# A change to a kernel

A Trainium2 kernel in raw Bass for eight cores. Each change is traced through the code before it is run; then its result is given, and at the end why.

## The inputs

From the reference program:

~~~python
D_MODEL = 1024
BATCH = 1
SEQ = 512
DEPTH = 2
ATT_HEADS = 8
ATT_KV_HEADS = 2
HEAD_DIM = 64
WINDOW = 128
ROT_DIM = HEAD_DIM // 4
ROPE_THETA = 500000.0
SGU_GROUPS = 8
SGU_GROUP_DIM = 64
CHUNK = 128
CONV_WIDTH = 3
CONV_DIM = D_MODEL
D_FF = 2816
PLE_DIM = 256
N_EVEN = (DEPTH + 1) // 2
N_ODD = DEPTH // 2
ALPHA = (2 * DEPTH) ** 0.25
BETA = (8 * DEPTH) ** -0.25
LN_EPS = 1e-5
Q_W = ATT_HEADS * HEAD_DIM
KV_W = ATT_KV_HEADS * HEAD_DIM
SGU_W = SGU_GROUPS * SGU_GROUP_DIM
AB_IN = Q_W + 2 * KV_W + 2 * SGU_W
AB_OUT = Q_W + SGU_W
kernel_name = "hybrid_gmlp_swa_shortconv_deepnorm"
_drawn_inputs = setup_inputs
def setup_inputs(seed: int = 0) -> dict:
    key = jax.random.key(seed)
    ks = jax.random.split(key, 24)
    nrm = jax.random.normal
    f32 = jnp.float32
    x = nrm(ks[0], (BATCH, SEQ, D_MODEL), f32)
    p = nrm(ks[1], (DEPTH, BATCH, SEQ, PLE_DIM), f32)
    offset = jax.random.randint(ks[2], (BATCH, 1), 0, 4096, dtype=jnp.int32)
    positions = offset + jnp.arange(SEQ, dtype=jnp.int32)[None, :]
    ln_g = 1.0 + 0.02 * nrm(ks[3], (DEPTH, 3, D_MODEL), f32)
    ln_b = 0.02 * nrm(ks[4], (DEPTH, 3, D_MODEL), f32)
    ffn_w_gate = nrm(ks[5], (DEPTH, 2, D_MODEL, D_FF), f32) * D_MODEL ** -0.5
    ffn_w_up = nrm(ks[6], (DEPTH, 2, D_MODEL, D_FF), f32) * D_MODEL ** -0.5
    ffn_w_down = nrm(ks[7], (DEPTH, 2, D_FF, D_MODEL), f32) * (D_FF ** -0.5 * BETA)
    ab_w_in = nrm(ks[8], (N_EVEN, D_MODEL, AB_IN), f32) * D_MODEL ** -0.5
    ab_sinks = nrm(ks[9], (N_EVEN, ATT_HEADS), f32)
    sgu_ln_g = 1.0 + 0.02 * nrm(ks[10], (N_EVEN, SGU_W), f32)
    sgu_ln_b = 0.02 * nrm(ks[11], (N_EVEN, SGU_W), f32)
    sgu_w_s = nrm(ks[12], (N_EVEN, SGU_GROUPS, CHUNK, CHUNK), f32) * CHUNK ** -0.5
    sgu_b_s = 1.0 + 0.1 * nrm(ks[13], (N_EVEN, SGU_GROUPS, CHUNK), f32)
    ab_w_out = nrm(ks[14], (N_EVEN, AB_OUT, D_MODEL), f32) * (AB_OUT ** -0.5 * BETA)
    sc_w_in = nrm(ks[15], (N_ODD, D_MODEL, 3 * CONV_DIM), f32) * D_MODEL ** -0.5
    sc_conv_w = nrm(ks[16], (N_ODD, CONV_WIDTH, CONV_DIM), f32) * CONV_WIDTH ** -0.5
    sc_w_out = nrm(ks[17], (N_ODD, CONV_DIM, D_MODEL), f32) * (CONV_DIM ** -0.5 * BETA)
    ple_w_proj = nrm(ks[18], (DEPTH, PLE_DIM, D_MODEL), f32) * PLE_DIM ** -0.5
    ple_w_gate = nrm(ks[19], (DEPTH, D_MODEL, D_MODEL), f32) * D_MODEL ** -0.5
    return {"x": x, "p": p, "positions": positions, "ln_g": ln_g, "ln_b": ln_b,
            "ffn_w_gate": ffn_w_gate, "ffn_w_up": ffn_w_up, "ffn_w_down": ffn_w_down,
            "ab_w_in": ab_w_in, "ab_sinks": ab_sinks, "sgu_ln_g": sgu_ln_g, "sgu_ln_b": sgu_ln_b,
            "sgu_w_s": sgu_w_s, "sgu_b_s": sgu_b_s, "ab_w_out": ab_w_out,
            "sc_w_in": sc_w_in, "sc_conv_w": sc_conv_w, "sc_w_out": sc_w_out,
            "ple_w_proj": ple_w_proj, "ple_w_gate": ple_w_gate}
def setup_inputs(seed=0):
    import zlib
    import numpy as np
    out = dict(_drawn_inputs(seed))
    spreads = {}
    factors = {'ab_sinks': 8.0, 'sgu_ln_g': 8.0, 'sgu_ln_b': 8.0, 'sgu_b_s': 3.789}
    for name, (base, spread) in spreads.items():
        noise = np.random.default_rng([zlib.crc32(name.encode()), seed]).standard_normal(out[name].shape)
        drawn = base * np.exp(spread * noise) if base else spread * noise
        out[name] = __import__('jax').numpy.asarray(drawn.astype(out[name].dtype))
    for name, factor in factors.items():
        out[name] = (out[name] * factor).astype(out[name].dtype)
    return out
~~~

## The kernel

This version passes the check below. Parts that the changes do not touch are left out, as marked.

~~~python
from contextlib import ExitStack
import concourse.bass as bass
import numpy as np
from concourse import mybir
F32 = mybir.dt.float32
F32R = mybir.dt.float32r
I32 = mybir.dt.int32
ALU = mybir.AluOpType
ACT = mybir.ActivationFunctionType
AX = mybir.AxisListType
P = 128
CORES = 8
SEQ = 512
OWN = SEQ // CORES
HALO = 2
MAIN = OWN + HALO
# ... lines 17 to 23 left out
PER = DT // QUADS
DEPTH = 2
D_FF = 2816
FT = D_FF // P
FJOBS = FT // 2
# ... lines 29 to 47 left out
def plan_slabs():
    first, n = {}, 0
    for layer in range(DEPTH):
        for half in range(2):
            for name, count in (("up", 2 * FJOBS), ("down", FT // 2)):
                first[name, layer, half] = n
                n += count
            if half == 0:
                stages = ((("q", 2), ("su", 1), ("kv", 1), ("sv", 2), ("su_rest", 1), ("mix_out", 4)) if layer == 0
                          else (("conv_in", 12), ("mix_out", 4)))
# ... lines 58 to 66 left out
    slot, after, load = [], [], []
    for n in range(n_slabs):
        at, s = min(free)
        free.remove((at, s))
        load.append(slot.count(s) + 1)
        slot.append(s)
        after.append(at)
        free.append((n + 1, s))
    return slot, after, load
def split_two_pi():
    c1 = float(np.floor(TWO_PI * 2.0 ** 9) / 2.0 ** 9)
    rest = TWO_PI - c1
    scale = 2.0 ** (11 - np.floor(np.log2(rest)))
    c2 = float(np.floor(rest * scale) / scale)
    return c1, c2, float(TWO_PI - c1 - c2)
def build_program(nc, weights, xT, pT, positions, ln_gb, sinks, sgu_gb, sgu_wT, sgu_b, conv_w,
                  consts, att_mask, sgu_mask, starts, outT):
    FIRST, N_SLABS = plan_slabs()
    GROWN_AT = FIRST["down", 0, 0] + FT // 2
    LATE_AT = FIRST["mix_out", 0] + 1
# ... lines 87 to 93 stand in the diff
    PARTS = [sum(m <= n for m in SPLIT) for n in range(N_SLABS)]
    def ring(n):
        return (PARTS[n] - 1) % RING
    def ahead(n):
        return SPLIT[min(PARTS[n] + RING, len(SPLIT)) - 1]
    ctx = ExitStack()
    with ctx:
        def sb(name, shape, dt=F32):
            return ctx.enter_context(nc.sbuf_tensor(name, shape, dt))
        def sem(name):
            return ctx.enter_context(nc.semaphore(name))
        w_hi = sb("w_hi", [P, RING, SLAB], F32R)
        w_lo, raw = [], []
        def padded(size):
            return (size + 31) // 32 * 32
        def add_slot(at):
            w_lo.append(nc.alloc_sbuf_tensor_at(f"w_lo{len(w_lo)}", [P, SLAB], F32R, offset=at))
            raw.append(nc.alloc_sbuf_tensor_at(f"raw{len(raw)}", [P, SLAB], F32, offset=at))
        def place(name, size):
# ... lines 113 to 122 left out
        first_size, main_size = padded(4 * FT * WIN), padded(4 * FT * MAIN)
        at = place("inner_space", max(2 * first_size, 2 * main_size + 4 * GROWN * SLAB) // 4)
        first_o = nc.alloc_sbuf_tensor_at("first_o", [P, FT, 2, WIN], F32R, offset=at)
        first_o_hi, first_o_lo = first_o[:, :, 0, :], first_o[:, :, 1, :]
        o_hi, o_lo = (nc.alloc_sbuf_tensor_at(f"o_{part}", [P, FT, MAIN], F32R, offset=at + i * main_size)
                      for i, part in enumerate(("hi", "lo")))
        o_pack = nc.alloc_sbuf_tensor_at("o_pack", [P, FT, 2 * OWN], F32R, offset=at)
        pack_hi, pack_lo = o_pack[:, :, 0:OWN], o_pack[:, :, OWN:2 * OWN]
# ... lines 131 to 145 left out
        for by_group in (normed, stats6, stats2, dev, shift):
            by_group["O"] = by_group["L"] = by_group["M"]
# ... lines 148 to 190 left out
        czT = sb("czT", [P, DT, HALO + MAIN])
        conv_y, conv_t = spatial["E"], spatial["M"]
        last_inner = conv_y[:, 0:2, 0:OWN]
        ple_s, ple_t = conv_c, conv_cz
        bank = [ctx.enter_context(nc.psum_tensor(f"bank{b}", [P, 512], F32)) for b in range(8)]
        loaded = [sem(f"loaded{s}") for s in range(RAW + GROWN + LATE)]
        hi_ready, lo_ready, slab_used = sem("hi_ready"), sem("lo_ready"), sem("slab_used")
# ... lines 198 to 218 left out
        low_summed, low_copied = sem("low_summed"), sem("low_copied")
# ... lines 220 to 224 left out
        for by_group in (xT_ready, x_hi_ready, x_lo_ready, var_ready, std_ready, shift_ready, normed_ready, x_turned):
            by_group["O"] = by_group["L"] = by_group["M"]
# ... lines 227 to 239 left out
        b_ready, b_turned, conv_ready, conv_hi, conv_lo = (sem(n) for n in ("b_ready", "b_turned", "conv_ready",
                                                                           "conv_hi", "conv_lo"))
# ... lines 242 to 245 left out
        TOK = {"E": EARLY, "M": MAIN, "L": MAIN, "O": OWN}
        AT = {"E": 0, "M": EARLY, "L": 0, "O": HALO}
# ... lines 248 to 250 left out
        FIRST_DOWN_BANKS, DOWN_BANKS = {"E": (4, 5), "M": (6, 7)}, {"M": (1, 3), "L": (1, 3), "O": (3, 5)}
        FIRST_X_BANKS, X_BANKS = {"E": (0, 0, 1), "M": (2, 1, 3)}, {"M": (7, 6, 2), "L": (7, 6, 2), "O": (7, 1, 2)}
        ADDED_BANKS = (7, 2)
        OUT_BANKS = ((3, 5), (3, 4))
        PLE_BANKS, GATE_BANKS = ((4, 5), (6, 4)), ((0, 6), (0, 1))
        ROWS_BANK, ROWS_AT = 3, HALF - GROUPS
        PLE_GROUP = ("L", "O")
# ... lines 258 to 261 left out
        def last_slab_of(d):
            return FIRST["down", 0, 0] + (FT * (d + 1) - 1) // BLOCKS
# ... lines 264 to 287 left out
        def x_high(k, g):
            return late_pack[:, k, 0:OWN] if g == "O" else cols(x_hi, k, g)
        def x_low(k, g):
            return late_pack[:, k, OWN:2 * OWN] if g == "O" else cols(x_lo, k, g)
# ... lines 292 to 302 left out
        def inner_places(layer, half, j):
            k = slice(2 * j, 2 * j + 2)
            if (layer, half) == PACKED_FFN:
                src = tiles(PACKED_TURN_BANK[j % 2], 2, MAIN)
                return pack_hi[:, k, :], pack_lo[:, k, :], src[:, :, HALO:MAIN]
# ... lines 308 to 311 left out
        def _(sp):
# ... lines 313 to 330 left out
            for h in range(QUADS):
                sp.wait_ge(xT_ready["M"][h], HALF_STEPS[h] * X_OF["ple", 1])
                sp.dma_start(outT[:, h * PER:(h + 1) * PER, :],
                             late_x[:, h * PER:(h + 1) * PER, HALO:MAIN]).then_inc(out_stored, 16)
# ... lines 335 to 354 left out
        def _(act):
            done, warmed = [0], [0]
            def split_to(last):
                for n in range(done[0], min(last + 1, N_SLABS)):
                    done[0] = n + 1
                    if n in DIRECT:
                        continue
                    act.wait_ge(loaded[SLOT[n]], 16 * SLOT_LOAD[n])
                    if PARTS[n] > RING:
                        act.wait_ge(slab_used, SPLIT[PARTS[n] - 1 - RING] + 1)
                    nc.scalar.activation(w_hi[:, ring(n), :], raw[SLOT[n]][:, :], ACT.Copy).then_inc(hi_ready, 1)
# ... lines 366 to 371 left out
            for h in range(QUADS):
                k = slice(h * PER, (h + 1) * PER)
                nc.scalar.activation(x_hi[:, k, :], x[:, k, :], ACT.Copy).then_inc(first_hi, 1)
            act.wait_ge(loaded[0], 16)
            for h in range(QUADS):
                for i in (2 * h, 2 * h + 1):
                    c = slice(i * PIECE, (i + 1) * PIECE)
# ... lines 379 to 381 left out
            for half, signal in enumerate((second_hi, hi_ready)):
                c = slice(half * SLAB // 2, (half + 1) * SLAB // 2)
# ... lines 384 to 397 left out
            def first_ffn():
# ... lines 399 to 402 left out
                for f in range(FT):
# ... lines 404 to 418 left out
                inner_high(FT - 1)
# ... lines 420 to 427 left out
            def ffn(layer, half):
                n0, count = FIRST["up", layer, half], FJOBS * (2 * layer + half - 1)
# ... lines 430 to 443 left out
                split_to(FIRST["down", layer, half] + 4)
                inner_high(FJOBS - 1)
                split_to(FIRST["down", layer, half] + 8)
                warm(ACT.Sqrt)
            def packed_ffn(layer, half):
                n0, count = FIRST["up", layer, half], FJOBS * (2 * layer + half - 1)
# ... lines 450 to 462 left out
                for h in range(QUADS):
                    act.wait_ge(slab_used, FIRST["ple_proj", 1] + 1)
# ... lines 465 to 475 left out
                split_to(FIRST["down", layer, half] + 4)
                inner_high(FJOBS - 1)
                split_to(FIRST["down", layer, half] + 8)
# ... lines 479 to 481 left out
                nc.scalar.activation(dev[g][0:TOK[g], 0:1], stats2[g][0:TOK[g], 1:2], ACT.Sqrt,
                                     bias=eps[0:TOK[g], 1:2]).then_inc(std_ready[g], 1)
            def normalise(g, i, h, banks):
                n = TOK[g]
                act.wait_ge(shift_ready[g], i + 1)
                nc.scalar.activation(normed[g][0:n, h * HALF:(h + 1) * HALF], sums(g, banks, h), ACT.Identity,
                                     scale=dev[g][0:n, 1:2], bias=shift[g][0:n, :]).then_inc(normed_ready[g][h], 1)
            def refresh(g, i, h, r, banks):
                act.wait_ge(x_turned[g], h + 1 if g == "E" else 3 * i + 3)
                for k in range(PER):
                    d = h * PER + k
                    ins = nc.scalar.activation(cols(x, d, g), x_tile(banks[g], d, TOK[g]), ACT.Identity,
                                               scale=gb[:, 0, i, d:d + 1], bias=gb[:, 1, i, d:d + 1])
                ins.then_inc(xT_ready[g][h], 1)
                act.wait_ge(xT_ready[g][h], r)
                nc.scalar.activation(x_high(slice(h * PER, (h + 1) * PER), g), quad(x, h, g), ACT.Copy).then_inc(x_hi_ready[g][h], 1)
            def norm(layer, which, last, banks, next_func):
                i, r = 3 * layer + which, X_OF[layer, which]
# ... lines 500 to 506 stand in the diff
                    split_to(last + (4 if which == 1 else 2))
                deviation(g, i)
                normalise(g, i, 1, banks)
                if g == "O":
                    split_to(last + 2)
                refresh(g, i, 1, r, x_banks(layer, which))
                if next_func is not None:
                    split_to(last + (4 if which == 1 or layer == 0 else 3))
                    warm(next_func)
                if (layer, which) == (0, 0):
                    split_to(last + 3)
                    deviation("E", i)
                    act.wait_ge(spatial_ready, 2)
                    for h in range(QUADS):
                        normalise("E", i, h, banks)
                    split_to(last + 4)
                    for h in range(QUADS):
                        refresh("E", i, h, r, x_banks(layer, which))
            def attention_mixer():
                kv, sv_first, su_rest, out = (FIRST[n, 0] for n in ("kv", "sv", "su_rest", "mix_out"))
                act.wait_ge(setup_ready, 5)
                for i, g in enumerate("ME"):
                    split_to(sv_first + i)
                    act.wait_ge(*((main_kv_done, 1) if g == "M" else (slab_used, kv + 1)))
                    for head in range(KV):
                        c = slice(head * HEAD_DIM, (head + 1) * HEAD_DIM)
# ... lines 533 to 539 left out
                for head in range(KV):
                    rows = slice(head * HEAD_DIM, (head + 1) * HEAD_DIM)
# ... lines 542 to 574 left out
                                         bias=shift[g][0:n, :]).then_inc(v_scaled, 1)
                scale_v(0, "E")
                scale_v(1, "M")
                act.wait_ge(pv_done, 1)
                nc.scalar.activation(att_whole, tiles(PV_BANK, 2, MAIN, 2 * MAIN), ACT.Copy).then_inc(att_ready, 1)
                nc.scalar.activation(o_hi[:, 0:2, :], tiles(PV_BANK, 2, MAIN), ACT.Copy).then_inc(attT_hi, 1)
                split_to(out + 2)
                act.wait_ge(sgu_turned, 1)
                nc.scalar.activation(inner_quad(o_hi, 1), tiles(SGUT_BANK, PER, MAIN), ACT.Copy).then_inc(sguT_hi, 1)
                split_to(out + 3)
            def conv_mixer():
                n0, out = FIRST["conv_in", 1], FIRST["mix_out", 1]
                def copy_out(dst, h, b, last, signal):
                    act.wait_ge(slab_used, last + 1)
                    nc.scalar.activation(dst[0:MAIN, h * HALF:(h + 1) * HALF], bank[b][0:MAIN, :],
                                         ACT.Copy).then_inc(signal, 1)
                def turned_product(h):
                    act.wait_ge(cz_turned, h + 1)
                    nc.scalar.activation(czT[:, h * PER:(h + 1) * PER, HALO:HALO + MAIN], tiles((7, 2)[h], PER, MAIN),
# ... lines 594 to 600 stand in the diff
                split_to(n0 + 7)
                copy_out(conv_c, 1, 3, n0 + 5, c_ready)
                turned_product(0)
                split_to(n0 + 11)
                turned_product(1)
                copy_out(conv_b, 0, 5, n0 + 9, b_ready)
                split_to(out + 1)
# ... lines 608 to 613 stand in the diff
                for h in range(QUADS):
                    split_to(n0 + 2 * h + 3)
                    act.wait_ge(slab_used, n0 + 2 * h + 2)
                    if packed:
                        nc.scalar.activation(low_rows[:, h, :], bank[GATE_BANKS[layer][h]][:, :], ACT.Copy).then_inc(gate_copied, 1)
                        act.wait_ge(gate_whole, h + 1)
                    nc.scalar.activation(ple_s[0:n, h * HALF:(h + 1) * HALF], bank[GATE_BANKS[layer][h]][0:n, :],
                                         ACT.Sigmoid).then_inc(sig_ready, 1)
                if layer < DEPTH - 1:
                    split_to(n0 + 6)
                    warm(ACT.Silu)
            for layer in range(DEPTH):
                ffn(layer, 0) if layer else first_ffn()
                norm(layer, 0, FIRST["down", layer, 0] + FT // 2 - 1, down_banks(layer, 0),
                     None)
                attention_mixer() if layer == 0 else conv_mixer()
                norm(layer, 1, FIRST["mix_out", layer] + 3, {g: OUT_BANKS[layer] for g in "LO"}, ACT.Silu)
                packed_ffn(layer, 1) if (layer, 1) == PACKED_FFN else ffn(layer, 1)
                norm(layer, 2, FIRST["down", layer, 1] + FT // 2 - 1, DOWN_BANKS, ACT.Sigmoid)
                embedding(layer)
        @block.vector
        def _(dve):
# ... lines 636 to 640 left out
            def split_to(last):
                for n in range(done[0], min(last + 1, N_SLABS)):
                    done[0] = n + 1
                    if n in DIRECT:
                        continue
                    dve.wait_ge(hi_ready, PARTS[n])
                    s = ring(n)
                    nc.vector.tensor_tensor(w_lo[SLOT[n]][:, :], raw[SLOT[n]][:, :], w_hi[:, s, :].bitcast(F32),
                                            ALU.subtract).then_inc(lo_ready, 1)
            def low(dst, whole, high, signal):
                nc.vector.tensor_tensor(dst, whole, high.bitcast(F32), ALU.subtract).then_inc(signal, 1)
            for h in range(QUADS):
                dve.wait_ge(first_hi, h + 1)
                k = slice(h * PER, (h + 1) * PER)
                low(x_lo[:, k, :], x[:, k, :], x_hi[:, k, :], first_lo)
            for h in range(QUADS):
                for i in (2 * h, 2 * h + 1):
                    c = slice(i * PIECE, (i + 1) * PIECE)
# ... lines 659 to 662 left out
                    low(w_lo[0][:, c], raw[0][:, c], w_hi[:, 0, c], head_lo if i < HEAD - 1 else lo_ready)
            for half, (split, count, signal) in enumerate(((second_hi, 1, second_lo), (hi_ready, 2, lo_ready))):
                dve.wait_ge(split, count)
                c = slice(half * SLAB // 2, (half + 1) * SLAB // 2)
                low(w_lo[1][:, c], raw[1][:, c], w_hi[:, 1, c], signal)
# ... lines 668 to 695 left out
            def parameter_parts():
                link(nc.vector.tensor_scalar(nsink[:, :], nsink[:, :], -1.0, None, ALU.mult))
                dve.wait_ge(p_hi_ready, 1)
                low(p_lo[:, :], p_raw[:, :], p_hi[:, :], p_lo_ready)
# ... lines 700 to 707 left out
            def first_ffn():
                def inner_low(f):
                    dve.wait_ge(wide_hi, f + 1)
                    low(first_o_lo[:, f, :], wide[:, f % 2, 0, :], first_o_hi[:, f, :], wide_lo)
                preparations = (angles, whole_turns, coarse_angles, reduced_angles, table_angles, parameter_parts)
                for f in range(FT):
# ... lines 714 to 729 left out
                inner_low(FT - 1)
# ... lines 731 to 737 left out
            def ffn(layer, half):
                n0, count = FIRST["up", layer, half], FJOBS * (2 * layer + half - 1)
                def inner_low(j):
                    dve.wait_ge(inner_hi, count + j + 1)
                    high, dst, src = inner_places(layer, half, j)
                    low(dst, src, high, inner_lo)
# ... lines 744 to 753 left out
                split_to(FIRST["down", layer, half] + 4)
                inner_low(FJOBS - 1)
            def packed_ffn(layer, half):
                n0, count = FIRST["up", layer, half], FJOBS * (2 * layer + half - 1)
# ... lines 758 to 764 left out
                def inner_low(j):
                    dve.wait_ge(inner_hi, count + j + 1)
                    high, dst, src = inner_places(layer, half, j)
                    low(dst, src, high, inner_lo)
# ... lines 769 to 775 left out
                split_to(FIRST["down", layer, half] + 4)
# ... lines 777 to 781 left out
                n = TOK[g]
                nc.vector.bn_aggr(stats2[g][0:n, :], stats6[g][0:n, 0:parts, :]).then_inc(signal, 1)
            def scale_and_shift(g, signal):
                n = TOK[g]
                link(nc.vector.reciprocal(dev[g][0:n, 1:2], dev[g][0:n, 0:1]))
                nc.vector.scalar_tensor_tensor(out=shift[g][0:n, :], in0=stats2[g][0:n, 0:1], scalar=-1.0,
                                               in1=dev[g][0:n, 1:2], op0=ALU.mult, op1=ALU.mult).then_inc(signal, 1)
            def pair(buf, p, g):
                return cols(buf, slice(2 * p, 2 * p + 2), g)
            def split_half(h, r, g):
                steps = PART_STEPS[h]
                dve.wait_ge(xT_ready[g][h], HALF_STEPS[h] * r)
                nc.vector.tensor_copy(quad(x_hi, h, g), quad(x, h, g)).then_inc(x_hi_ready[g][h], steps)
                dve.wait_ge(x_hi_ready[g][h], steps * r)
                nc.vector.tensor_tensor(quad(x_lo, h, g), quad(x, h, g), quad(x_hi, h, g).bitcast(F32),
                                        ALU.subtract).then_inc(x_lo_ready[g][h], steps)
            def sum_statistics(g, banks, h):
                return statistics(g, [(h, sums(g, banks, h))])
            def norm(layer, which, last, banks):
# ... lines 801 to 807 stand in the diff
                    else:
                        dve.wait_ge(*((main_summed, 1) if first else (slab_used, last + 1)))
                whole_sums(0)
                sum_statistics(g, banks, 0)
                whole_sums(1)
                link(sum_statistics(g, banks, 1))
                aggregate(g, QUADS, var_ready[g])
                dve.wait_ge(std_ready[g], i + 1)
                scale_and_shift(g, shift_ready[g])
                src = x_banks(layer, which)[g]
                def scale_tile(d):
                    return nc.vector.tensor_scalar(cols(x, d, g), x_tile(src, d, n), gb[:, 0, i, d:d + 1],
                                                   gb[:, 1, i, d:d + 1], ALU.mult, ALU.add)
                def normalise(at, size):
                    return nc.vector.tensor_scalar(normed[g][0:n, at:at + size], sums(g, banks, 0)[:, at:at + size],
                                                   stats2[g][0:n, 0:1], dev[g][0:n, 1:2], ALU.subtract, ALU.mult)
                def pair_high(p):
                    dve.wait_ge(xT_ready[g][0], 4 * r - 2 + 2 * p)
                    nc.vector.tensor_copy(x_high(slice(2 * p, 2 * p + 2), g), pair(x, p, g)).then_inc(x_hi_ready[g][0], 1)
                def pair_low(p):
                    dve.wait_ge(x_hi_ready[g][0], 2 * r - 1 + p)
                    k = slice(2 * p, 2 * p + 2)
                    low(x_low(k, g), pair(x, p, g), x_high(k, g), x_lo_ready[g][0])
                if g == "O":
                    for p in range(2):
                        normalise(p * QUARTER, QUARTER).then_inc(normed_ready[g][0], 1)
                    dve.wait_ge(x_turned[g], 3 * i + 1)
                    scale_tile(0)
                    scale_tile(1).then_inc(xT_ready[g][0], 2)
                    dve.wait_ge(x_turned[g], 3 * i + 2)
                    scale_tile(2)
                    pair_high(0)
                    scale_tile(3).then_inc(xT_ready[g][0], 2)
# ... lines 841 to 847 stand in the diff
                    for d in range(PER):
                        if d % 2 == 0:
                            dve.wait_ge(x_turned[g], 3 * i + d // 2 + 1)
                        scale_tile(d).then_inc(xT_ready[g][0], 1)
                    split_half(0, r, g)
                dve.wait_ge(x_hi_ready[g][1], r)
                k = slice(PER, DT)
                low(x_low(k, g), quad(x, 1, g), x_high(k, g), x_lo_ready[g][1])
                if first:
                    dve.wait_ge(early_summed, 1)
                    sum_statistics("E", banks, 0)
                    link(sum_statistics("E", banks, 1))
                    aggregate("E", QUADS, var_ready["E"])
                    dve.wait_ge(std_ready["E"], 1)
                    scale_and_shift("E", shift_ready["E"])
                    split_to(last + 4)
                    for h in range(QUADS):
                        dve.wait_ge(x_hi_ready["E"][h], r)
                        low(quad(x_lo, h, "E"), quad(x, h, "E"), quad(x_hi, h, "E"), x_lo_ready["E"][h])
                        if h == 0:
                            gate_rest()
                split_to(last + (4 if g == "O" and which == 1 else 3))
# ... lines 870 to 880 left out
            def attention_mixer():
                q, sv_first, su_rest, out = (FIRST[n, 0] for n in ("q", "sv", "su_rest", "mix_out"))
# ... lines 883 to 885 left out
                split_to(FIRST["kv", 0])
# ... lines 887 to 896 left out
                def mask_and_max(b):
                    h, pair = slice(2 * KV * b, 2 * KV * (b + 1)), probs[0:m, :, 2 * b:2 * b + 2, :]
# ... lines 899 to 935 left out
                u, own = su[0:m, :], mixed[0:m, :]
                nc.vector.scalar_tensor_tensor(out=own, in0=u, scalar=MIX_SCALE, in1=gain[0:m, :], op0=ALU.mult, op1=ALU.mult)
                link(nc.vector.scalar_tensor_tensor(out=u, in0=u, scalar=MIX_SCALE, in1=rest[0:m, :], op0=ALU.mult, op1=ALU.mult))
                dve.wait_ge(attT_hi, 1)
                low(o_lo[:, 0:2, :], tiles(PV_BANK, 2, MAIN), o_hi[:, 0:2, :], attT_lo)
                dve.wait_ge(mixed_done, 1)
                link(nc.vector.tensor_tensor(own, own, bank[MIX_BANK][0:m, :], ALU.mult))
                nc.vector.tensor_tensor(own, own, u, ALU.add).then_inc(sgu_ready, 1)
                split_to(out + 2)
                dve.wait_ge(sguT_hi, 1)
                low(inner_quad(o_lo, 1), tiles(SGUT_BANK, PER, MAIN), inner_quad(o_hi, 1), sguT_lo)
                split_to(out + 3)
            def conv_mixer():
                n0, out, m = FIRST["conv_in", 1], FIRST["mix_out", 1], MAIN
                def gated(h):
                    c = slice(h * HALF, (h + 1) * HALF)
                    dve.wait_ge(c_ready, h + 1)
                    dve.wait_ge(slab_used, n0 + 4 * h + 4)
                    nc.vector.scalar_tensor_tensor(out=conv_cz[0:m, c], in0=conv_c[0:m, c], scalar=started[0:m, 0:1],
                                                   in1=bank[(1, 4)[h]][0:m, :], op0=ALU.mult,
                                                   op1=ALU.mult).then_inc(cz_ready, 1)
                def convolve(h, now=range(HALO + 1)):
                    dve.wait_ge(czT_ready, h + 1)
                    k = slice(h * PER, (h + 1) * PER)
                    y, t = conv_y[:, k, :], conv_t[:, k, :]
                    for tap in now:
                        z = czT[:, k, tap:tap + MAIN]
                        w = taps[:, tap, k].unsqueeze(2).broadcast_to([P, PER, MAIN])
                        link(nc.vector.tensor_tensor(y if tap == 0 else t, z, w, ALU.mult))
                        if tap > 0:
                            link(nc.vector.tensor_tensor(y, y, t, ALU.add))
                def gate_out(h):
                    k = slice(h * PER, (h + 1) * PER)
                    y = conv_y[:, k, :]
# ... lines 970 to 978 stand in the diff
                convolve(0, (0, 1))
                split_to(n0 + 8)
                gated(1)
                split_to(n0 + 9)
                convolve(0, (2,))
                split_to(out)
                gate_out(0)
                convolve(1)
                split_to(out + 1)
                gate_out(1)
                split_to(out + 2)
            def embedding(layer):
                n0, r, g = FIRST["ple_gate", layer], X_OF["ple", layer], PLE_GROUP[layer]
                n = TOK[g]
                for h in range(QUADS):
                    c = slice(h * HALF, (h + 1) * HALF)
                    split_to(n0 + 3 + (h if g == "O" else 2 * h))
                    dve.wait_ge(sig_ready, QUADS * layer + h + 1)
                    proj = ple_t[0:n, c] if g == "O" else bank[PLE_BANKS[layer][h]][0:n, :]
# ... lines 998 to 1003 left out
            for layer in range(DEPTH):
                ffn(layer, 0) if layer else first_ffn()
                norm(layer, 0, FIRST["down", layer, 0] + FT // 2 - 1, down_banks(layer, 0))
                attention_mixer() if layer == 0 else conv_mixer()
                norm(layer, 1, FIRST["mix_out", layer] + 3, {g: OUT_BANKS[layer] for g in "LO"})
                packed_ffn(layer, 1) if (layer, 1) == PACKED_FFN else ffn(layer, 1)
                norm(layer, 2, FIRST["down", layer, 1] + FT // 2 - 1, DOWN_BANKS)
                embedding(layer)
        @block.tensor
        def _(pe):
# ... lines 1014 to 1026 left out
            def x_slab(n, s, banks, g, width=HALF, refresh=None, late=None):
                per = SLAB // width
                pe.wait_ge(lo_ready, PARTS[n])
                for kk in range(per):
                    k = s * per + kk
# ... lines 1032 to 1039 left out
                    last = three_passes(bank[banks[g]][0:TOK[g], 0:width], cols(x_hi, k, g), cols(x_lo, k, g),
                                        n, slice(kk * width, (kk + 1) * width), k == 0, k == DT - 1)
                    if late is not None and kk == 1:
# ... lines 1043 to 1053 left out
            def add_x(banks, groups, start=False):
                for g in groups:
                    for k in range(DT):
                        out = bank[banks[g][k // PER]][0:TOK[g], (k % PER) * P:(k % PER + 1) * P]
                        for part in (x_hi, x_lo):
                            nc.tensor.matmul(out, cols(part, k, g), ident_r[:, :], start=start and k % PER == 0 and part is x_hi, stop=False)
            def out_slab(n, d, slabs, banks, groups, parts, done=slab_used, start=True):
                pe.wait_ge(lo_ready, PARTS[n])
                def product(kk, h, g):
                    k, c = 2 * d + kk, slice(kk * D + h * HALF, kk * D + (h + 1) * HALF)
                    return three_passes(bank[banks[g][h]][0:TOK[g], :], *parts(k, g), n, c,
                                        start and k == 0, k == 2 * slabs - 1)
                if d < slabs - 1 or "M" not in groups:
                    for kk in range(2):
                        for g in groups:
                            for h in range(QUADS):
                                last = product(kk, h, g)
                else:
                    for h in range(QUADS):
                        for kk in range(2):
                            last = product(kk, h, "M")
# ... lines 1075 to 1078 left out
            def two_passes(out, packed, high, n, c, start, stop):
                def weights_high():
                    return nc.tensor.matmul(out[:, :], packed, w_hi[:, ring(n), c], start=start, stop=stop)
                def weights_low():
                    return nc.tensor.matmul(out[0:OWN, :], high, w_lo[SLOT[n]][:, c], start=False, stop=False)
# ... lines 1084 to 1088 left out
            def whole_x_slab(n, b):
# ... lines 1090 to 1092 left out
                for k in range(PER):
                    last = nc.tensor.matmul(bank[b][0:OWN, :], cols(x, k, "O"), raw[SLOT[n]][:, k * HALF:(k + 1) * HALF],
                                            start=False, stop=False)
                last.then_inc(slab_used, 1)
            def packed_x_slab(n, s, b, refresh=None):
                pe.wait_ge(lo_ready, PARTS[n])
                for kk in range(PER):
                    k = s * PER + kk
                    h = k // PER
                    if refresh is not None and h == 0 and k % 2 == 0:
                        pe.wait_ge(x_hi_ready["O"][h], 2 * refresh - 1 + k // 2)
                        pe.wait_ge(x_lo_ready["O"][h], 2 * refresh - 1 + k // 2)
                    elif refresh is not None and k % PER == 0:
                        pe.wait_ge(x_hi_ready["O"][h], refresh)
                        pe.wait_ge(x_lo_ready["O"][h], refresh)
                    last = two_passes(bank[b], x_pack(k), x_pack(k)[:, 0:OWN], n, slice(kk * HALF, (kk + 1) * HALF), k == 0, k == DT - 1)
# ... lines 1109 to 1117 left out
            def packed_slab(n, d, slabs, banks):
                pe.wait_ge(lo_ready, PARTS[n])
                for h in range(QUADS):
                    for kk in range(2):
                        k, c = 2 * d + kk, slice(kk * D + h * HALF, kk * D + (h + 1) * HALF)
                        last = two_passes(bank[banks[h]], o_pack[:, k, :], pack_hi[:, k, :], n, c, k == 0, k == 2 * slabs - 1)
                    if d == slabs - 1 and h == 0:
                        last.then_inc(low_summed, 1)
                last.then_inc(slab_used, 1)
            def whole_slab(n, own, banks, folded, final):
                pe.wait_ge(loaded[SLOT[n]], 16 * SLOT_LOAD[n])
                for h in range(QUADS):
                    if folded is not None:
                        pe.wait_ge(low_copied, QUADS * folded + h + 1)
                        nc.tensor.matmul(bank[banks[h]][0:OWN, :], ident_r[:, OWN:2 * OWN], low_rows[:, h, :],
                                         start=False, stop=False, skip_group_check=True)
                    for kk in range(2):
                        c = slice(kk * D + h * HALF, kk * D + (h + 1) * HALF)
                        last = nc.tensor.matmul(bank[banks[h]][0:OWN, :], own(kk), raw[SLOT[n]][:, c], start=False,
                                                stop=final and kk == 1, skip_group_check=True)
                    if final and h == 0:
                        last.then_inc(half_summed, 1)
                last.then_inc(slab_used, 1)
            def turn(out, src, n, width=P):
                return nc.tensor.transpose(out, src, ident[0:n, 0:n])
            def down(layer, half, ready, between):
                n0, banks = FIRST["down", layer, half], DOWN_BANKS
                for d in range(FT // 2):
                    ready(d)
                    out_slab(n0 + d, d, FT // 2, banks, "M", main_parts)
                    if d == 0:
                        add_x(banks, "L")
# ... lines 1150 to 1159 left out
            def first_down():
                n0 = FIRST["down", 0, 0]
                def turn_tile(d):
                    pe.wait_ge(tile_whole, d + 1)
                    h, c = d // PER, slice((d % PER) * P, (d % PER + 1) * P)
# ... lines 1165 to 1172 left out
                pe.wait_ge(wide_summed, 2 * FT - 2)
                for b in range(DT * FT):
                    d, k = divmod(b, FT)
                    n, c = n0 + b // BLOCKS, slice(b % BLOCKS * P, (b % BLOCKS + 1) * P)
# ... lines 1177 to 1188 left out
                    last = nc.tensor.matmul(out[:, 0:WIN], w_lo[SLOT[n]][:, c], first_o_hi[:, k, :], start=False, stop=k == FT - 1)
                    if k == FT - 1:
# ... lines 1191 to 1207 left out
            def first_ffn():
# ... lines 1209 to 1211 left out
                for f in range(FT):
# ... lines 1213 to 1216 left out
                    for i, b in enumerate(WIDE_BANKS[f % 2]):
                        for k in range(DT):
# ... lines 1219 to 1228 left out
                            c = slice((2 * k + i) * P, (2 * k + i + 1) * P)
# ... lines 1230 to 1235 left out
            def ffn(layer, half, refresh, late=None):
                n0, count = FIRST["up", layer, half], FJOBS * (2 * layer + half - 1)
                def turn_inner(j):
# ... lines 1239 to 1241 left out
                    for kk in range(2):
                        last = turn(bank[TURN_BANK][:, kk * MAIN:(kk + 1) * MAIN],
                                    inner[0:MAIN, j % 2, kk * P:(kk + 1) * P], MAIN)
# ... lines 1245 to 1251 left out
                down(layer, half, lambda d: pe.wait_ge(inner_lo, count + d + 1), lambda: turn_inner(FJOBS - 1))
            def packed_ffn(layer, half, refresh):
                pe.wait_ge(zero_ready, 1)
                n0, down0, count = FIRST["up", layer, half], FIRST["down", layer, half], FJOBS * (2 * layer + half - 1)
# ... lines 1256 to 1258 left out
                def turn_inner(j):
# ... lines 1260 to 1264 left out
                    for kk in range(2):
                        last = turn(bank[PACKED_TURN_BANK[j % 2]][:, kk * MAIN + HALO:(kk + 1) * MAIN],
                                    inner[0:OWN, j % 2, kk * P:(kk + 1) * P], OWN)
# ... lines 1268 to 1280 left out
                slabs = FT // 2 - 1
                for d in range(slabs):
                    pe.wait_ge(inner_lo, count + d + 1)
                    packed_slab(down0 + d, d, slabs, DOWN_BANKS["O"])
                    if d == 0:
                        make_whole(FJOBS - 1)
                        turn_inner(FJOBS - 2)
                        add_packed_x(DOWN_BANKS["O"])
# ... lines 1289 to 1291 left out
                whole_slab(down0 + slabs, lambda kk: last_inner[:, kk, :], DOWN_BANKS["O"], 1, True)
# ... lines 1293 to 1306 left out
            def norm(layer, which, between=None):
                pe.wait_ge(p_hi_ready, 1)
                keep_warm(BEFORE_TURN[layer, which])
                if (layer, which) in PACKED:
                    turn_x("O", 3 * layer + which, X_BANKS)
                    if between is not None:
                        between()
                    keep_warm(AFTER_TURN[layer, which])
                else:
                    turn_x("M", 3 * layer + which, X_BANKS, between or (lambda: keep_warm(BETWEEN_TURNS)))
            def attention_mixer():
                q, su_first, kv, sv_first, su_rest, out = (FIRST[n, 0] for n in ("q", "su", "kv", "sv", "su_rest", "mix_out"))
# ... lines 1319 to 1345 left out
                for g in range(KV):
                    pe.wait_ge(probs_ready, g + 1)
                    for j in range(QT):
                        c = slice(j * m, (j + 1) * m)
# ... lines 1350 to 1352 left out
                banks = {"M": OUT_BANKS[0]}
                pe.wait_ge(gelu_v, 2)
                add_x(banks, "M", start=True)
# ... lines 1356 to 1363 left out
                for i, g in enumerate("EM"):
                    n = TOK[g]
                    pe.wait_ge(v_scaled, i + 1)
                    for grp in range(GROUPS):
                        c = slice(grp * GROUP_DIM, (grp + 1) * GROUP_DIM)
# ... lines 1369 to 1379 left out
                for kk in range(2):
                    for h in range(QUADS):
                        last = nc.tensor.matmul(bank[OUT_BANKS[0][h]][0:m, :], att_whole[:, kk, :],
                                                raw[SLOT[out + 1]][:, kk * D + h * HALF:kk * D + (h + 1) * HALF], start=False, stop=False)
# ... lines 1384 to 1386 left out
                    out_slab(out + d, d, 4, banks, "M", main_parts, start=False)
            def conv_mixer():
                n0, out, m = FIRST["conv_in", 1], FIRST["mix_out", 1], MAIN
                def turn_cz(h):
                    pe.wait_ge(cz_ready, h + 1)
                    for k in range(PER):
                        d = h * PER + k
                        last = turn(bank[(7, 2)[h]][:, k * m:(k + 1) * m], conv_cz[0:m, d * P:(d + 1) * P], m)
                    last.then_inc(cz_turned, 1)
                def turn_b(h):
                    pe.wait_ge(b_ready, h + 1)
                    for k in range(PER):
                        d = h * PER + k
                        last = turn(bank[(0, 1)[h]][:, k * m:(k + 1) * m], conv_b[0:m, d * P:(d + 1) * P], m)
                    last.then_inc(b_turned, 1)
                x_job(n0, 0, X_OF[1, 0])
                x_job(n0 + 2, 1)
                x_job(n0 + 4, 3)
                turn_cz(0)
# ... lines 1406 to 1420 stand in the diff
                pe.wait_ge(p_lo_ready, 1)
                for kk, h in parts:
                    c = slice((layer * PLE_T + kk + 1) * MAIN - tokens, (layer * PLE_T + kk + 1) * MAIN)
                    last = three_passes(bank[PLE_BANKS[layer][h]][0:tokens, :], p_hi[:, c], p_lo[:, c], n,
                                        slice(kk * D + h * HALF, kk * D + (h + 1) * HALF), kk == 0, kk == PLE_T - 1)
                if (PLE_T - 1, QUADS - 1) in parts:
                    last.then_inc(slab_used, 1)
            def embedding(layer):
                n0, g = FIRST["ple_gate", layer], PLE_GROUP[layer]
                m = TOK[g]
                def turn_added(h):
                    pe.wait_ge(ple_ready, QUADS * layer + h + 1)
                    for k in range(PER):
                        d = h * PER + k
                        last = turn(bank[ADDED_BANKS[h]][:, k * m:(k + 1) * m], ple_t[0:m, d * P:(d + 1) * P], m)
                    last.then_inc(ple_turned, 1)
                def make_whole(h):
                    pe.wait_ge(gate_copied, h + 1)
                    add_low_rows(GATE_BANKS[layer][h], h, gate_whole)
                if g == "O":
# ... lines 1441 to 1473 left out
def window(core):
    first = OWN * core - HALO - EARLY
# ... lines 1476 to 1488 left out
def kernel(x, p, positions, ln_g, ln_b, ffn_w_gate, ffn_w_up, ffn_w_down, ab_w_in, ab_sinks, sgu_ln_g,
# ... lines 1490 to 1505 left out
    for layer in range(DEPTH):
        for half in range(2):
# ... lines 1508 to 1510 left out
            if (layer, half) == (0, 0):
                tiled = wd[layer, half].reshape(FT, P, DT, P).transpose(1, 2, 0, 3)
                stream.append(tiled.reshape(P, FT // 2, SLAB).transpose(1, 0, 2))
# ... lines 1514 to 1536 left out
    def core_inputs(core):
# ... lines 1538 to 1543 left out
        main = max(OWN * core - HALO, 0)
        pw = np.zeros((DEPTH, MAIN, PLE_T * P), np.float32)
        pw[:, main - (OWN * core - HALO):] = p[:, main:end]
        sw = np.zeros((WIN, GROUPS, MAIN), np.float32)
        bias = np.zeros((MAIN, GROUPS), np.float32)
        for i in range(main - (OWN * core - HALO), MAIN):
            t = OWN * core - HALO + i
# ... lines 1551 to 1555 left out
        own = {
# ... lines 1557 to 1561 left out
        return {**shared, **{name: np.ascontiguousarray(a) for name, a in own.items()}}
# ... lines 1563 to 1570 left out
~~~

## The check

Each version is built for the chip and then run in the instruction-level simulator with its race detector on. The run must end, and the outputs must be finite and agree with the reference within bounds. A version can fail by a data race, a semaphore race, a deadlock, NaN or inf, wrong values, a read of memory that it has not written, or a refusal by the build. The simulator fills memory that was never written with NaN and refuses most reads of bytes that still belong to an earlier tile.

## Change 1, to the kernel above

~~~diff
--- before.py
+++ after.py
@@ -87,7 +87,7 @@
     SLOT, SLOT_AFTER, SLOT_LOAD = plan_slots(N_SLABS, [(GROWN_AT, RAW + s) for s in range(GROWN)] +
                                              [(LATE_AT, RAW + GROWN + s) for s in range(LATE)])
     DIRECT = {FIRST["q", 0], FIRST["up", 0, 1], FIRST["ple_gate", 0], FIRST["up", 1, 0], FIRST["conv_in", 1],
-              FIRST["mix_out", 1] + 2, FIRST["mix_out", 1] + 3, FIRST["down", 1, 1] + FT // 2 - 1,
+              FIRST["mix_out", 1] + 1, FIRST["mix_out", 1] + 3, FIRST["down", 1, 1] + FT // 2 - 1,
               FIRST["mix_out", 0] + 1,
               *(FIRST["up", 1, 1] + 2 * j for j in WHOLE_JOBS)}
     SPLIT = [n for n in range(N_SLABS) if n not in DIRECT]
@@ -500,7 +500,7 @@
                 g = "O" if (layer, which) in PACKED else "M" if (layer, which) == (0, 0) else "L"
                 split_to(last + (3 if g == "L" else 2 if which < 2 else 1))
                 if g == "O":
-                    low_last = last - (2 if which == 1 else 1)
+                    low_last = last - 1
                     for h, (signal, count) in enumerate(((low_summed, which), (slab_used, low_last + 1))):
                         act.wait_ge(signal, count)
                         nc.scalar.activation(low_rows[:, h, :], bank[banks[g][h]][:, :], ACT.Copy).then_inc(low_copied, 1)
@@ -594,7 +594,7 @@
                                          ACT.Copy).then_inc(czT_ready, 1)
                 def high(h):
                     act.wait_ge(conv_ready, h + 1)
-                    k = slice(h * PER, (h + 1) * PER)
+                    k = slice(h * PER, h * PER + 2)
                     nc.scalar.activation(pack_hi[:, k, :], conv_y[:, k, HALO:MAIN], ACT.Copy).then_inc(conv_hi, 1)
                 split_to(n0 + 3)
                 copy_out(conv_c, 0, 0, n0 + 1, c_ready)
@@ -608,6 +608,7 @@
                 high(0)
                 copy_out(conv_b, 1, 6, n0 + 11, b_ready)
                 split_to(out + 3)
+                high(1)
                 warm(ACT.Sqrt)
             def embedding(layer):
                 n0, n, packed = FIRST["ple_gate", layer], TOK[PLE_GROUP[layer]], PLE_GROUP[layer] == "O"
@@ -801,7 +802,7 @@
                 i, r, first = 3 * layer + which, X_OF[layer, which], (layer, which) == (0, 0)
                 g = "O" if (layer, which) in PACKED else "M" if (layer, which) == (0, 0) else "L"
                 n = TOK[g]
-                split_to(last + ((3 if which == 1 else 1) if g == "O" else 3 if which == 2 else 2))
+                split_to(last + ((2 if which == 1 else 1) if g == "O" else 3 if which == 2 else 2))
                 def whole_sums(h):
                     if h == 0:
                         dve.wait_ge(half_summed, i + 1)
@@ -841,7 +842,7 @@
                     pair_low(0)
                     pair_high(1)
                     pair_low(1)
-                    split_to(last + 4 - which)
+                    split_to(last + (4 - which))
                 else:
                     for p in range(2):
                         normalise(p * QUARTER, QUARTER).then_inc(normed_ready[g][0], 1)
@@ -970,9 +971,9 @@
                     dve.wait_ge(b_turned, h + 1)
                     nc.vector.scalar_tensor_tensor(out=y, in0=y, scalar=MIX_SCALE, in1=tiles((0, 1)[h], PER, MAIN),
                                                    op0=ALU.mult, op1=ALU.mult).then_inc(conv_ready, 1)
-                    if h == 0:
-                        dve.wait_ge(conv_hi, 1)
-                        low(pack_lo[:, k, :], y[:, :, HALO:MAIN], pack_hi[:, k, :], conv_lo)
+                    dve.wait_ge(conv_hi, h + 1)
+                    k = slice(h * PER, h * PER + 2)
+                    low(pack_lo[:, k, :], conv_y[:, k, HALO:MAIN], pack_hi[:, k, :], conv_lo)
                 split_to(n0 + 5)
                 gated(0)
                 split_to(n0 + 7)
@@ -1406,15 +1407,17 @@
                 x_job(n0 + 6, 4)
                 x_job(n0 + 8, 5, between=lambda: turn_cz(1))
                 x_job(n0 + 10, 6, between=lambda: turn_b(0))
+                def own(d):
+                    return lambda kk: conv_y[:, 2 * d + kk, HALO:MAIN]
                 pe.wait_ge(conv_lo, 1)
-                for d in range(2):
-                    packed_slab(out + d, d, 2, OUT_BANKS[1])
-                    if d == 0:
-                        turn_b(1)
-                        add_x({"O": OUT_BANKS[1]}, "O")
+                packed_slab(out, 0, 3, OUT_BANKS[1])
+                turn_b(1)
+                add_x({"O": OUT_BANKS[1]}, "O")
+                whole_slab(out + 1, own(1), OUT_BANKS[1], None, False)
+                pe.wait_ge(conv_lo, 2)
+                packed_slab(out + 2, 2, 3, OUT_BANKS[1])
                 pe.wait_ge(conv_ready, 2)
-                for d in (2, 3):
-                    whole_slab(out + d, lambda kk: conv_y[:, 2 * d + kk, HALO:MAIN], OUT_BANKS[1], 0 if d == 2 else None, d == 3)
+                whole_slab(out + 3, own(3), OUT_BANKS[1], 0, True)
             def embedding_products(layer, parts):
                 n, tokens = FIRST["ple_proj", layer], TOK[PLE_GROUP[layer]]
                 pe.wait_ge(lo_ready, PARTS[n])
~~~

### Trace

1. Hunks, in order.
 - `DIRECT`: `mix_out,1 + 2` leaves and `+ 1` enters. This touches `SPLIT`, `PARTS`, `ring`, and the counts of `hi_ready`/`lo_ready`.
 - ACT `norm`: `low_last = last - 1` for every packed norm; touches the `slab_used` wait before the copy into `low_rows`.
 - ACT `high(h)`: two tiles instead of four, `h*PER` to `h*PER+2`, in `pack_hi`.
 - ACT `conv_mixer`: new `high(1)` after `split_to(out + 3)`; `conv_hi` reaches 2.
 - DVE `norm`: first split goes to `last + 2` instead of `last + 3` where `which == 1`.
 - DVE `norm`: only parentheses around `4 - which`.
 - DVE `gate_out`: wait and `low` now run for both halves, two tiles each; `conv_lo` reaches 2.
 - PE `conv_mixer`: order is packed `out`, whole `out+1`, packed `out+2`, whole `out+3`; banks `OUT_BANKS[1] = (3, 4)`.

2. `DIRECT`. Let o be `FIRST["mix_out", 1]`. The old `SPLIT` near it reads ..., n0+11, o, o+1, o+4, then the up slabs; the new one reads ..., n0+11, o, o+2, o+4, then the up slabs. Its length is unchanged. With PARTS[o] = q, PARTS[o+2] is q+1 in both versions, and every slab from o+4 on keeps its count and ring position. PARTS[o+1] drops to q, but o+1 is no longer used through `ring`. PE now calls `packed_slab` on o and o+2, both split, and `whole_slab` on o+1 and o+3, both direct. No mismatch.

3. Is the raw slab o+1 still fp32 when PE reads it? `w_lo` and `raw` share an address, and DVE overwrites raw only for slabs outside `DIRECT`; both `split_to` loops skip o+1. `whole_slab` waits `loaded[SLOT[n]], 16 * SLOT_LOAD[n]`. `plan_slots` takes no `DIRECT`, so slots and load counts are unchanged. `whole_slab` increments `slab_used` once, as `packed_slab` does, so slab counts stay one per slab in order.

4. Tiles. With PER = 4, `high(0)` covers k = 0, 1 and `high(1)` k = 4, 5. `packed_slab(out, 0, 3)` reads k = 0, 1; `packed_slab(out + 2, 2, 3)` reads k = 4, 5. `own(1)` reads conv_y tiles 2, 3 and `own(3)` tiles 6, 7. All eight tiles are summed once. Unwritten pack tiles 2, 3, 6, 7 are not read here. Shapes of `low` are [128, 2, 64] for `pack_lo`, `conv_y[:, k, HALO:MAIN]` and `pack_hi`. `k` is rebound only after y has been built, so the gating product still covers four tiles.

5. Is conv_y tile 2 complete before PE reads it in slab o+1? PE has waited `conv_lo, 1`. Chain: the DVE gate product increments `conv_ready`; ACT `high(0)` waits `conv_ready, 1` and increments `conv_hi`; DVE waits `conv_hi, 1` and `low` increments `conv_lo`. A value of 1 therefore follows the completed gate product over tiles 0 to 3. The same chain orders DVE's own read of conv_y, which matters because the Trainium skill's VectorE page says the DRAIN does not make a same-engine read-after-write safe. `convolve(1)` meanwhile writes tiles 4 to 7 of conv_y only. Slab o+2 waits `conv_lo, 2`, slab o+3 also `conv_ready, 2`. Closed.

6. Does the new `conv_hi, 2` wait make a cycle? ACT order: `split_to(out + 1)` (now only o), `high(0)`, `copy_out(conv_b, 1, 6, ...)`, `split_to(out + 3)` (splits o+2), `high(1)`. DVE order: `split_to(out)`, `gate_out(0)`, `convolve(1)`, `split_to(out + 1)` (nothing), `gate_out(1)`, `split_to(out + 2)`. PE: packed o, `turn_b(1)`, `add_x`, whole o+1, then `conv_lo, 2`.
 The ACT split of o+2 needs the slab `RING` entries back: o for one, n0+11 for two, earlier beyond. RING is in left-out lines, but all of these finish without `high(1)`. The slot for o+2 is freed by some slab no later than o+1, whose waits on `conv_lo, 1` and b_ready 2 rest on `high(0)` and `copy_out`, both earlier on ACT than `high(1)`. `gate_out(1)` needs b_turned 2 from `turn_b(1)`, placed before the new waits. ACT then reaches `high(1)`, DVE passes conv_hi 2, does `low`, then splits o+2 with its hi part already issued. PE proceeds. No cycle.

7. Later splits. The slab reusing o+2's ring place waits for `slab_used` o+3 where it waited for o+2. ACT meets this at the earliest in `norm`, `split_to(last + 2)` = o+5, ahead of the low copies. Does slab o+2 need those copies? It needs only `lo_ready` and `conv_lo, 2`; `low_copied` is waited on in slab o+3. So it closes in either place. The `w_hi` ring overwrite of o+2's high part waits for that completion as well.
 DVE's first split in norm now stops at o+5, which ACT has split before the low copies. o+6 follows at `split_to(last + (4 - which))` = o+7 - 1 = o+6, and the last `split_to` goes to o+7. Nothing is lost.

8. Low-row fold. `packed_slab` signals `low_summed` when `d == slabs - 1 and h == 0`: for d = 2, slabs = 3 that holds once, value 1. Slab o does not signal, d = 0. ACT waits `low_summed, 1` and copies bank 3 while PE may write bank 4: distinct banks. It then waits `slab_used, low_last + 1` = o+3 with last = o+3, so bank 4 is complete. For which = 2, the expression was already `last - 1`, and the second signal takes `low_summed` to 2. PE slab o+3 waits `low_copied` 1 for bank 3 and 2 for bank 4 before writing. The fold moved to o+3, so no rows from o+2 are missed.

9. Accumulation. `start` holds only at k == 0, in slab o; `stop` at k == 5, slab o+2. Between these come `add_x` and slab o+1, all `start=False`. The Trainium skill's PSUM page says `first_mm` clears the bank's bits and later writes add where a bit is set: slab o sets them across 128 partitions and 512 columns, so slab o+1 adds to rows 0:64 and slab o+2 adds everywhere. Slab o+1 uses `skip_group_check=True` with `stop=False` inside a group that is still open. Slab o+2 then carries on with the group opened in o. Operands are fp32 SBUF against fp32 SBUF, 64 columns by 512, legal for TensorE. `half_summed` is raised only by the final slab, as before.

10. New bytes in `o_pack`. Tiles 4, 5 are bytes 2048 to 3072 of the region, inside 22 * 512 = 11264, under 2 * 5824 = 11648. Earlier `o_hi` readers are the down slabs of (1, 0), complete long before ACT waited `slab_used` at n0+12. The later overwrite is `packed_ffn` j = 2: ACT has waited `slab_used` o+3 in norm, so PE's read of tiles 4, 5 is complete, and DVE's `pack_lo` write follows through `inner_hi`. `last_inner` takes conv_y tiles 0, 1, not read by slab o+1.

11. Weighing. No fault was found. The riskiest new access is slab o+1's read of conv_y tiles 2, 3 under `pe.wait_ge(conv_lo, 1)`, closed by `act.wait_ge(conv_ready, h + 1)` in `high(0)`; the fold is closed by `low_last = last - 1`. Left-out lines hold RING, the SP loads and the users of `ahead`; the printed lines give no conflict with them. The forecast is a pass.

Verdict before the run: it passes the check (chance of passing: 90 in 100).

### Result

The version passed the check.

## Why change 1 passed

A near version failed with a data race:

~~~text
PsumBankConflict: PSUM bank conflict (core 0): Activation READ(bank4) and the earlier PE WRITE(bank4) both use PSUM bank 4, partitions 0-31, and nothing orders them: the earlier instruction is PE instruction #2568 and engine Activation is only synchronized with PE instructions through #2564.
Prior Instruction I-5568 :  PE Matmult out=[dt.float32@bank4_set:[[512, 128], [1, 512]]] in=[dt.float32r@w_hi_set+5632:[[8192, 128], [1, 512]], dt.float32r@o_pack_78_set+640:[[2816, 128], [1, 128]]] start_tensor_calc=False stop_tensor_calc=True tile_size=(128, 128) tile_position=(0, 0)  update:S[slab_used]++1
[cut]
~~~

From that version to this one:

~~~diff
--- before.py
+++ after.py
@@ -501,5 +501,5 @@
                 split_to(last + (3 if g == "L" else 2 if which < 2 else 1))
                 if g == "O":
-                    low_last = last - (2 if which == 1 else 1)
+                    low_last = last - 1
                     for h, (signal, count) in enumerate(((low_summed, which), (slab_used, low_last + 1))):
                         act.wait_ge(signal, count)
~~~

The easiest place to break was ACT's copy of bank 4 into `low_rows` in the packed `norm`. The new PE order ends its packed work with `packed_slab(out + 2, 2, 3, OUT_BANKS[1])`, one slab later than before. With o for `FIRST["mix_out", 1]`, `last` is o+3, so `low_last = last - 1` makes ACT wait for `slab_used` at o+3. That count comes from slab o+2's final matmul into bank 4.

The near version kept `last - 2`, so it waited only for o+2, the completion of slab o+1. Bank 3 was still ordered by `low_summed`, but bank 4 was not. The message names ACT's read of bank 4 and PE #2568, which carries `S[slab_used]++1`. Its operand `o_pack` +640 is tile 5, since 640 / 128 = 5, the second tile of slab o+2. ACT was ordered only through #2564, likely the `low_summed` matmul.

The rule comes from the message: two engines on one bank and partitions need an order. The Trainium skill's PSUM page agrees and says the chip does not arbitrate. The pass settles nothing about the chip.

The fold also moved to `whole_slab(out + 3, own(3), OUT_BANKS[1], 0, True)`, where `low_copied` orders PE's next write to each bank after ACT's copy of that bank.

The trace in hindsight. The forecast was right. Step 8 decided it: `low_last + 1` is o+3, so bank 4 is complete before ACT copies it. Step 7 places the reuse too early at "ACT meets this at the earliest in norm, `split_to(last + 2)` = o+5". The near message prints a `w_hi` row of 8192 elements; with SLAB 2048, RING is 4. The reuse of o+2's place has count q+5, while o+5 has at most q+3, so it comes no earlier than `split_to(last + 4)`, o+7, after the low copies. The closing of that step stands. Steps 6 and 7 worked without the left-out RING, and step 3 without SP's load waits; the pass shows no fault from either in the simulator.

To carry over. When reordering moves the last packed slab of an accumulation, recompute the count that ACT waits for before it copies each bank, and check that the fold of the copied rows comes after that slab.
